# A change to a kernel

A Trainium2 kernel in Tile. Each change is traced through the code before it is run; then its result is given, and at the end why.

## The inputs

From the reference program:

~~~python
D_MODEL = 1024
BATCH = 1
SEQ = 256
DEPTH = 2
GRID_W = 64
CTX_LEN = 256
RMS_EPS = 1e-6
ROPE_BASE = 10000.0
FNET_GROUPS = 4
FNET_GROUP_DIM = 64
FNET_WIDTH = FNET_GROUPS * FNET_GROUP_DIM
NA_HEADS = 12
NA_HEAD_DIM = 64
NA_WIDTH = NA_HEADS * NA_HEAD_DIM
NA_KH = 8
NA_KW = 16
NA_KEYW = 2 * NA_KW
NA_NCB = GRID_W // NA_KW
AB_IN = FNET_WIDTH + 3 * NA_WIDTH
AB_OUT = FNET_WIDTH + NA_WIDTH
RET_HEADS = 4
RET_DK = D_MODEL // RET_HEADS
RET_DV = 2 * RET_DK
RET_QK = RET_HEADS * RET_DK
RET_V = RET_HEADS * RET_DV
RET_IN = 2 * RET_QK + 2 * RET_V
RET_CHUNK = 128
N_EXPERTS = 16
N_GROUPS = 4
EXPERTS_PER_GROUP = N_EXPERTS // N_GROUPS
TOP_K = 2
D_EXPERT = D_MODEL // 2
kernel_name = 'hybrid_fnet_natten_retnet_moe_dit'
_drawn_inputs = setup_inputs
def setup_inputs(seed: int = 0) -> dict:
    key = jax.random.key(seed)
    ks = jax.random.split(key, 20)
    n_even = (DEPTH + 1) // 2
    n_odd = DEPTH // 2
    def nrm(k, shape, scale):
        return jax.random.normal(k, shape, jnp.float32) * scale
    base_decay = -(5.0 + jnp.arange(RET_HEADS, dtype=jnp.float32)) * math.log(2.0)
    return {
        'x': nrm(ks[0], (BATCH, SEQ, D_MODEL), 1.0),
        'c': nrm(ks[1], (BATCH, D_MODEL), 1.0),
        'ctx': nrm(ks[2], (BATCH, CTX_LEN, D_MODEL), 1.0),
        'c_ctx': nrm(ks[3], (D_MODEL,), 1.0),
        'ada_w': nrm(ks[4], (DEPTH, D_MODEL, 6 * D_MODEL), 0.5 * D_MODEL ** -0.5),
        'ada_b': nrm(ks[5], (DEPTH, 6 * D_MODEL), 0.02),
        'norm_g': 1.0 + nrm(ks[6], (DEPTH, 2, D_MODEL), 0.02),
        'final_norm_g': 1.0 + nrm(ks[7], (D_MODEL,), 0.02),
        'mixab_w_in': nrm(ks[8], (n_even, D_MODEL, AB_IN), D_MODEL ** -0.5),
        'mixab_w_out': nrm(ks[9], (n_even, AB_OUT, D_MODEL), AB_OUT ** -0.5),
        'na_rpb': nrm(ks[10], (n_even, NA_HEADS, 2 * NA_KH - 1, 2 * NA_KW - 1), 0.1),
        'ret_w_in': nrm(ks[11], (n_odd, D_MODEL, RET_IN), D_MODEL ** -0.5),
        'ret_w_out': nrm(ks[12], (n_odd, RET_V, D_MODEL), RET_V ** -0.5),
        'ret_decay': base_decay[None, None, :] + nrm(ks[13], (n_odd, 2, RET_HEADS), 0.05),
        'router_w': nrm(ks[14], (D_MODEL, N_EXPERTS), D_MODEL ** -0.5),
        'router_b': nrm(ks[15], (N_EXPERTS,), 0.01),
        'moe_w1': nrm(ks[16], (DEPTH, N_EXPERTS, D_MODEL, D_EXPERT), D_MODEL ** -0.5),
        'moe_w3': nrm(ks[17], (DEPTH, N_EXPERTS, D_MODEL, D_EXPERT), D_MODEL ** -0.5),
        'moe_w2': nrm(ks[18], (DEPTH, N_EXPERTS, D_EXPERT, D_MODEL), D_EXPERT ** -0.5),
    }
def setup_inputs(seed=0):
    import zlib
    import numpy as np
    out = dict(_drawn_inputs(seed))
    spreads = {}
    factors = {'final_norm_g': 2.863, 'na_rpb': 8.0}
    for name, (base, spread) in spreads.items():
        noise = np.random.default_rng([zlib.crc32(name.encode()), seed]).standard_normal(out[name].shape)
        drawn = base * np.exp(spread * noise) if base else spread * noise
        out[name] = __import__('jax').numpy.asarray(drawn.astype(out[name].dtype))
    for name, factor in factors.items():
        out[name] = (out[name] * factor).astype(out[name].dtype)
    return out
~~~

## The kernel

This version passes the check below. Parts that the changes do not touch are left out, as marked.

~~~python
from contextlib import ExitStack
import numpy as np
import concourse.bass as bass
import concourse.tile as tile
from concourse import mybir
F32 = mybir.dt.float32
F32R = mybir.dt.float32r
BF = mybir.dt.bfloat16
I32 = mybir.dt.int32
AF = mybir.ActivationFunctionType
ALU = mybir.AluOpType
AX = mybir.AxisListType
PSUM = bass.MemoryType.PSUM
DRAM = bass.MemoryType.DRAM
D = 1024
EPS = 1e-6
NH = 12
NEG = -1.0e30
SH1, SC1, G1, SH2, SC2, G2 = range(6)
C_ID, C_W4, C_PIDX, C_SEL, C_P = 0, 128, 132, 133, 149
# ... lines 21 to 23 left out
C_W = C_CS + 512
def host_constants():
    cst = np.zeros((128, C_W), np.float32)
# ... lines 27 to 64 left out
class Net:
    def __init__(self, ctx, tc, A, out, stop=None, dbg=None):
        self.ctx, self.tc, self.nc, self.A, self.out = ctx, tc, tc.nc, A, out
# ... lines 68 to 73 left out
        self.sm = self.pool(ctx, "sm", 4)
        self.dram = self.pool(ctx, "dram", 1, space=DRAM)
        self.pre = {}
    def pool(self, es, name, bufs, **kw):
        if kw.get("space") != DRAM:
            kw.setdefault("reuse_waits", "tile")
        return es.enter_context(self.tc.tile_pool(name=name, bufs=bufs, **kw))
    def add_slots(self, es, name, n, side=None, late=False):
        p = self.pool(es, f"{name}{self.uid}", n, **({"side": side} if side else {}))
        self.uid += 1
        slots = self.ring[name]
# ... lines 85 to 88 left out
    def add_raw(self, es, n, late=False):
        self.add_slots(es, "raw", n, "right", late)
    def add_hl(self, es, n, side=None):
        self.add_slots(es, "hl", n, side)
    def next_slot(self, name):
        slots = self.ring[name]
# ... lines 95 to 101 left out
        name, idx, k0, kn, c0, cn = key
# ... lines 103 to 127 left out
    def weight(self, key, pool=0):
        if ("s", key) in self.pre:
            return self.pre.pop(("s", key))
        return self.split(self.load(key), pool)
    @staticmethod
    def wk(w, k, cs=slice(None)):
        n = w[0][0].shape[1]
        hi, lo = w[k // n]
        return hi[:, k % n, cs], lo[:, k % n, cs]
    def rsqrt(self, v):
        nc = self.nc
        n = v.shape[1]
        t = self.sm.tile([128, n], I32, tag="rs_t", name="rs_t")
        y = self.sm.tile([128, n], I32, tag="rs_y", name="rs_y")
        a = self.sm.tile([128, n], F32, tag="rs_a", name="rs_a")
        nc.vector.tensor_scalar(t, v.bitcast(I32), 1, None, ALU.logical_shift_right)
        nc.vector.tensor_scalar(y, t, -1.0, 1597463007.0, ALU.mult, ALU.add)
        yf = y.bitcast(F32)
        hv = self.sm.tile([128, n], F32, tag="rs_h", name="rs_h")
        nc.vector.tensor_scalar(hv, v, -0.5, None, ALU.mult)
        for _ in range(3):
            if n == 1:
                nc.vector.scalar_tensor_tensor(a, yf, hv, yf, ALU.mult, ALU.mult)
            else:
                nc.vector.tensor_tensor(a, yf, yf, ALU.mult)
                nc.vector.tensor_tensor(a, a, hv, ALU.mult)
            nc.vector.scalar_tensor_tensor(yf, a, 1.5, yf, ALU.add, ALU.mult)
        return yf
# ... lines 156 to 158 left out
        ss = self.sm.tile([128, n], F32, tag=f"rms_ss{n}", name="rms_ss")
# ... lines 160 to 163 left out
    def prologue(self):
        nc, A = self.nc, self.A
        c = self.const.tile([128, C_P], F32, name="cst")
        es = ExitStack()
# ... lines 168 to 171 left out
        self.cst = c
        self.ident = c[:, C_ID:C_ID + 128]
# ... lines 174 to 178 left out
        with self.tc.tile_pool(name="prop", bufs=1, space=PSUM, reuse_waits="tile") as p:
# ... lines 180 to 186 left out
        self.rb = self.const.tile([128, 16], F32, name="rb")
        nc.gpsimd.dma_start(self.rb, A["router_b"].partition_broadcast(128))
        nc.gpsimd.tensor_scalar(self.rb, self.rb, 0.5, None, ALU.add)
        self.sc = self.const.tile([128, 4, 4, 4], F32, name="sc")
        self.cb = self.const.tile([128, 3, 128], BF, name="cb")
# ... lines 192 to 198 left out
        nc, A = self.nc, self.A
        vec, ch = c // 2, c % 2
        scale = vec in (SC1, SC2)
# ... lines 202 to 206 left out
        ps = aps[0].tile([128, 512], F32, tag=aps[1], name="ada_ps")
# ... lines 208 to 223 left out
                tp = psp.tile([128, 512], F32, tag="tp", name="ada_tp")
# ... lines 225 to 234 left out
    def ada_step(self, aps, psp, n=1):
        for _ in range(n):
            if self.ada_q:
                self.ada_chunk(*self.ada_q.pop(0), aps, psp)
    def mod_bc(self, pool, layer, vec, i, tag="bc", bufs=None):
        t = pool.tile([128, D], F32, tag=tag, name=tag, bufs=bufs)
        self.nc.gpsimd.dma_start(t, self.modrow[layer, vec][i:i + 1].partition_broadcast(128))
        return t
    def mm3(self, out, lhs, rhs, first, last):
        (lh, ll), (rh, rl) = lhs, rhs
        mm = self.nc.tensor.matmul
        mm(out, lh, rh, start=first, stop=False)
        mm(out, lh, rl, start=False, stop=False)
        self.mm_last = mm(out, ll, rh, start=False, stop=last)
    def norm_scale(self, t, x):
        nc = self.nc
        ss = self.sm.tile([128, 2], F32, tag="r_ss", name="nss")
# ... lines 252 to 263 left out
        tk = slice(128 * (t % 2), 128 * (t % 2) + 128)
        for b0 in (0, 4):
            tp = psp.tile([128, 512], F32, tag="tp", name="nT")
# ... lines 267 to 282 left out
        nc, A, tc = self.nc, self.A, self.tc
# ... lines 284 to 305 left out
                            tp = psp.tile([128, 512], F32, tag="tp", name="nT")
# ... lines 307 to 357 left out
                    at = wa.tile([128, 4, 256], F32, name="at")
# ... lines 359 to 457 left out
                        tmp = wc.tile([128, 512], F32, tag="tmp", name="tmp", bufs=2)
# ... lines 459 to 521 left out
                tp = psp.tile([128, 512], F32, tag="tp", name="pT")
# ... lines 523 to 539 left out
    def decay_setup(self):
        nc, A = self.nc, self.A
        self.dmat = [self.dram.tile([128, 1024], F32, name=f"dmat{i}") for i in range(4)]
        with self.tc.tile_pool(name="dec", bufs=1, reuse_waits="tile", side="right") as s:
# ... lines 544 to 588 left out
    def transpose_split(self, src, blocks, hi, lo, psp, n=128):
        nc = self.nc
        for b0 in range(0, blocks, 4):
            tp = psp.tile([128, 512], F32, tag="tp", name="tsp")
            w = min(4, blocks - b0)
            for b in range(w):
                nc.tensor.transpose(tp[:, 128 * b:128 * b + 128], src[:, 128 * (b0 + b):128 * (b0 + b) + 128],
                                    self.ident)
            tv = tp.rearrange("p (b q) -> p b q", q=128)[:, 0:w]
            nc.scalar.activation(hi[:, b0:b0 + w], tv, AF.Copy)
# ... lines 599 to 604 stand in the diff
            hps = self.pool(es, f"moe_h{layer}", 2, space=PSUM)
            aps = self.pool(es, f"moe_a{layer}", 1, space=PSUM)
            fin = [self.ada_mm(1, c, (hps, "h"), psp) for c in self.fill]
            R = self.route(layer, NT, rp, psp)
            with self.tc.issue_after(R["dve"].ins):
# ... lines 610 to 652 stand in the diff
        self.xc = [xr.tile([128, 8, 256], F32R, name=f"r_xc{i}") for i in range(2)]
        self.kc = [xr.tile([128, 2, 256], F32R, name=f"r_kc{i}") for i in range(2)]
        self.v0 = xr.tile([128, 512], F32, name="r_v0")
        self.ret_wv = wv = [self.weight(("ret_w_in", (), 4 * i, 4, 2048, 512), 2) for i in range(2)]
        self.ret_w0 = w0 = self.weight(self.ret_keys(0)[0], 2)
        self.ada_q = [(1, c) for c in (4, 5, 6, 7, 8, 9)]
        hp = hps, "h"
        after = lambda i: self.tc.issue_after(i.ins)
        x = X["xg"]
        xms = lambda: ep.tile([128, 4, 128], F32, tag="g", name="xm")
        mm, add = self.combine(2, 15)
        last = self.norm_scale(2, x[0])
        with after(last):
            mm, add = self.combine(3, 15)
        last = self.norm_scale(3, x[1])
# ... lines 668 to 679 left out
        self.k_ctx(w0, hps.tile([128, 2, 256], F32, tag="h", name="k_ps"), slice(0, 256))
        self.ada_step(hp, psp)
    def vproj(self, ws, x, t, ps):
        tk = slice(128 * t, 128 * t + 128)
# ... lines 684 to 692 left out
        self.nc.scalar.activation(hi, src, AF.Copy, scale=scale)
# ... lines 694 to 699 left out
    def add_gated(self, t, n, ps, pool, tmp=None):
        nc, h = self.nc, self.h
        ns = slice(512 * n, 512 * n + 512)
# ... lines 703 to 706 left out
    def combine(self, t, e):
        X = self.X
        for n in range(2):
            ns = slice(512 * n, 512 * n + 512)
            acc = X["acc"].get((t, n))
            ps = X["psp"].tile([128, 512], F32, tag="tp", name="f_ps") if acc is None else acc
            e0 = X["done"][t]
            for k in range(e0, e + 1):
                S, yh, yl = X["y"][k]
                st = S[:, 128 * t:128 * t + 128]
                win = t not in X["at"]
                first = k == (e0 if win else 0)
                last = k == (e if win else 15)
                self.nc.tensor.matmul(ps, st, yh[:, ns], start=first, stop=False)
                mm = self.nc.tensor.matmul(ps, st, yl[:, ns], start=False, stop=last)
            if win and e < 15:
                f = self.facc[:, t, ns]
                if e0 == 0:
                    self.nc.vector.tensor_copy(f, ps)
                else:
                    self.nc.vector.tensor_tensor(f, f, ps, ALU.add)
            elif e == 15:
                add = self.add_gated(t, n, ps, X["ep"])
        X["done"][t] = e + 1
        return mm, (add if e == 15 else None)
    def route_setup(self, layer, NT, psp):
        nc = self.nc
        self.xd = self.dram.tile([128 * NT, D], F32, name=f"xd{layer}")
        self.rss, self.rr, self.rq, self.rf, self.xm = {}, {}, [], [], {}
# ... lines 736 to 740 left out
        ps = psp.tile([128, 512], F32, tag="tp", name="rb_ps")
# ... lines 742 to 746 left out
            pb = psp.tile([128, 512], F32, tag="tp", name="rb_bc")
            nc.tensor.matmul(pb[:, 0:16], self.ident[0:2, i:i + 1].to_broadcast([2, 128]), rows, start=True, stop=True)
            nc.vector.tensor_copy(self.rbm[i], pb[:, 0:16])
    def route_half(self, layer, wp, psp, xms=None, flush=False):
# ... lines 751 to 757 left out
    def route_part(self, layer, t, n, wp, psp, xms):
        nc = self.nc
        V = nc.vector
# ... lines 761 to 765 left out
        ns = slice(512 * n, 512 * n + 512)
        x = self.h[:, t, ns]
        xm, B2 = self.xm[t], self.B2
        st = self.st[t % len(self.st)][:, 128 * (t % 4):128 * (t % 4) + 128]
        tp = psp.tile([128, 512], F32, tag="tp", name="rT")
# ... lines 771 to 773 left out
        xT = wp.tile([128, 4, 128], F32, tag="xT2", name="xT2", bufs=2)
        nc.scalar.copy(xT, tp.rearrange("p (b q) -> p b q", q=128))
        ss = self.sm.tile([128, 2], F32, tag=f"rss{t}", name="rss", bufs=1) if n == 0 else self.rss[t]
        self.rss[t] = ss
        jk = wp.tile([128, 512], F32, tag="rjk", name="rjk", bufs=1)
        nc.scalar.activation(jk, x, AF.Square, accum_out=ss[:, n:n + 1])
# ... lines 780 to 784 left out
        def finish():
# ... lines 786 to 790 left out
            sc = self.sc[:, t].rearrange("p g l -> p (g l)")
            sp = wp.tile([128, 128], F32, tag="strips", name="strips", bufs=2)
            V.tensor_copy(sp, st)
            lg = psp.tile([128, 512], F32, tag="tp", name="lg")
            nc.tensor.matmul(lg[:, 0:16], sp, self.cst[:, C_SEL:C_SEL + 16], start=True, stop=True)
            V.scalar_tensor_tensor(sc, lg[:, 0:16], r, self.rbm[t // 2], ALU.mult, ALU.add)
            self.rt_act = nc.scalar.activation(sc, sc, AF.Tanh, scale=0.5)
            nc.scalar.activation(xm, xm, AF.Copy, scale=r)
# ... lines 799 to 804 stand in the diff
        R = {}
        sm = lambda name, shape, dt=F32: rp.tile(shape, dt, name=f"{name}_{layer}")
        sc = self.sc[:, 0:NT]
        G = [128, NT, 4, 4]
# ... lines 809 to 828 stand in the diff
        m2, o2 = first_max(b2, "b")
        V.tensor_tensor(m1, m1, m2, ALU.add)
        _, og = first_max(m1.rearrange("p (t g) -> p t g", g=4), "g")
        ogb = og[:, :, :, None].to_broadcast(G)
        of = sm("of", [128, 2, NT, 16])
# ... lines 834 to 836 left out
        sel = sm("sel", [128, NT + 1, 16], BF)
        V.memset(sel[:, NT], 0.0)
        V.tensor_tensor(sel[:, 0:NT], of[:, 0], of[:, 1], ALU.add)
        rk = psp.tile([128, 512], F32, tag="tp", name="rk")
# ... lines 841 to 845 left out
        rkv = rk[:, :n].rearrange("p (t e) -> p t e", e=16)
        va = sm("va", [128, 2, NT, 32], BF)
        vb = sm("vb", [128, 2, NT, 16], BF)
        for k in range(2):
            for t in range(NT):
# ... lines 851 to 859 stand in the diff
            V.tensor_tensor(t16[:, k], of[:, k], rkv[:, 0:NT], ALU.mult)
        V.tensor_reduce(rank, t16, AX.X, ALU.add)
        R.update(rank=rank, va=va, vb=vb)
        R["tok"] = sm("tok", [128, 16], I32)
        R["gw"] = sm("gw", [128, 16])
        oslot = [sm(f"os{i}", [128, 128], BF) for i in range(2 * NT)]
# ... lines 866 to 868 left out
        rkt = sm("rkt", [128, 1])
        V.tensor_reduce(rkt, rkv[:, NT], AX.X, ALU.max)
        R["ovf"] = sm("ovi", [128, 1], I32)
        V.tensor_scalar(R["ovf"], rkt, 128.0, None, ALU.is_gt)
        def weights():
            w = sm("wk", [128, 2, NT])
            one = sm("one", [128, NT])
            for k in range(2):
                V.tensor_tensor(t16[:, k], of[:, k], sc.rearrange("p t g l -> p t (g l)"), ALU.mult)
            V.tensor_reduce(w, t16, AX.X, ALU.add)
            V.tensor_tensor(one, w[:, 0], w[:, 1], ALU.add)
            V.reciprocal(one, one)
            for k in range(2):
                V.tensor_tensor(w[:, k], w[:, k], one, ALU.mult)
            wb = sm("wb", [128, 3, 2, NT], BF)
            for j in range(3):
                V.tensor_copy(wb[:, j], w)
                if j < 2:
                    V.tensor_tensor(w, w, wb[:, j], ALU.subtract)
            wv = R["wv"] = sm("wv", [128, 2, NT, 3, 16], BF)
            for j in range(3):
                V.tensor_tensor(wv[:, :, :, j], of, wb[:, j, :, :, None].to_broadcast([128, 2, NT, 16]), ALU.mult)
            return self.slot_weights(NT, R, psp, R["gw"], oslot)
# ... lines 892 to 894 left out
    def slots(self, NT, R, p, ps, tok, tk, oslot):
        nc = self.nc
        V = nc.vector
        tb = ps.tile([128, 512], F32, tag="tp", name="tb")
        i = 0
        for k in range(2):
            for t in range(NT):
                rk = R["rank"][:, k, t:t + 1]
                if p:
                    rs = self.sm.tile([128, 1], F32, tag="rshift", name="rshift")
                    V.tensor_scalar(rs, rk, -128.0 * p, None, ALU.add)
                    rk = rs
                V.tensor_scalar(oslot[i], self.cb[:, 2], rk, None, ALU.is_equal)
                nc.tensor.matmul(tb[:, 0:32], oslot[i], R["va"][:, k, t], start=(i == 0), stop=False)
                nc.tensor.matmul(tb[:, 0:16], oslot[i], R["vb"][:, k, t], start=False, stop=(i == 2 * NT - 1))
                i += 1
        V.tensor_copy(tk, tb[:, 16:32])
        V.scalar_tensor_tensor(tk, tk, 4194304.0, tb[:, 0:16], ALU.add, ALU.add)
        return V.tensor_copy(tok, tk)
    def slot_weights(self, NT, R, ps, gw, oslot):
        nc = self.nc
        tb = ps.tile([128, 512], F32, tag="tp", name="tbw")
# ... lines 917 to 923 left out
        nc.vector.tensor_tensor(gw, gw, tb[:, 16:32], ALU.add)
        return nc.vector.tensor_tensor(gw, gw, tb[:, 32:48], ALU.add)
    def gather(self, x, xd, idx, T):
        self.nc.gpsimd.indirect_dma_start(out=x, out_offset=None, in_=xd[:, :],
                                          in_offset=bass.IndirectOffsetOnAxis(ap=idx, axis=0),
# ... lines 929 to 964 stand in the diff
            self.gather(X["xg"][e % len(X["xg"])], self.xd, X["R"]["tok"][:, e:e + 1], X["T"])
    def e_tr(self, e):
        X = self.X
        if e < 16:
            xh, xl = X["xs"][e % 2]
            self.transpose_split(X["xg"][e % len(X["xg"])], 8, xh, xl, X["psp"])
    def e_hid(self, e, nm, half):
        X = self.X
        if e >= 16:
            return
        if half == 0:
            X["hs"][e, nm] = X["hps"].tile([128, 512], F32, tag="h", name="h_ps")
        xh, xl = X["xs"][e % 2]
        wt = self.weight((nm, (X["layer"], e), 4 * half, 4, 0, 512))
        for k in range(4):
            kk = 4 * half + k
            self.mm3(X["hs"][e, nm], (xh[:, kk], xl[:, kk]), self.wk(wt, k), kk == 0, kk == 7)
# ... lines 982 to 989 stand in the diff
        gw = R["gw"]
        self.e_hid(e, "moe_w1", 1)
        if 0 < e < 15:
            self.combine_prev(e)
        self.e_hid(e, "moe_w3", 0)
# ... lines 995 to 997 left out
        if e == 15:
            with self.tc.issue_after(self.mm_last.ins):
                self.combine_prev(e)
        g = ep.tile([128, 512], F32, tag="g", name="g")
        nc.scalar.activation(g, hs[e, "moe_w1"], AF.Silu)
        nc.vector.tensor_tensor(g, g, hs[e, "moe_w3"], ALU.mult)
# ... lines 1004 to 1010 stand in the diff
        self.e_hid(e + 1, "moe_w1", 0)
        S = ep.tile([128, T], F32R, tag="S", name="S", bufs=X["keep"])
        self.onehot(S, NT, R["tokf"][:, e:e + 1])
        yh = ep.tile([128, D], F32R, tag="yh", name="yh", bufs=X["keep"])
        yl = ep.tile([128, D], F32R, tag="yl", name="yl", bufs=X["keep"])
        X["y"][e] = S, yh, yl
        for n in range(2):
            ns = slice(512 * n, 512 * n + 512)
            wt = self.weight(("moe_w2", (layer, e), 0, 4, 512 * n, 512))
            ps = psp.tile([128, 512], F32, tag="tp", name="y_ps")
            for k in range(4):
                self.mm3(ps, (gh[:, k], gl[:, k]), self.wk(wt, k), k == 0, k == 3)
            nc.scalar.activation(yh[:, ns], ps, AF.Copy, scale=gw[:, e:e + 1])
            nc.vector.scalar_tensor_tensor(yl[:, ns], ps, gw[:, e:e + 1], yh[:, ns].bitcast(F32),
                                           ALU.mult, ALU.subtract)
    def overflow(self, rv, x, xT):
        nc, A, tc, X = self.nc, self.A, self.tc, self.X
# ... lines 1028 to 1035 stand in the diff
            tok, gw, tokf = small("ftok", I32), small("fgw"), small("ftokf")
            for p in range(1, NT):
                self.slots(NT, R, p, psp, tok, tokf, R["oslot"])
                self.slot_weights(NT, R, psp, gw, R["oslot"])
                for e in range(16):
# ... lines 1041 to 1043 left out
                        tp = psp.tile([128, 512], F32, tag="tp", name="ftp")
# ... lines 1045 to 1047 left out
                        ps = psp.tile([128, 512], F32, tag="tp", name="fh_ps")
# ... lines 1049 to 1056 left out
                        tp = psp.tile([128, 512], F32, tag="tp", name="ftp")
# ... lines 1058 to 1061 left out
                        ps = psp.tile([128, 512], F32, tag="tp", name="fy_ps")
# ... lines 1063 to 1067 left out
                    self.onehot(S, NT, tokf[:, e:e + 1])
                    for t in range(NT):
                        for n in range(2):
                            ps = psp.tile([128, 512], F32, tag="tp", name="ff_ps")
# ... lines 1072 to 1079 stand in the diff
        nc, A, tc = self.nc, self.A, self.tc
        h = self.h
        with ExitStack() as es:
            big = self.pool(es, "r_big", 1)
            psp = self.pool(es, "r_tp", 2, space=PSUM)
            xl = [big.tile([128, 8, 256], F32R, name=f"r_xl{i}") for i in range(2)]
            xs = [xl, self.xc]
            with ExitStack() as es1:
                ogp = self.pool(es1, "r_og", 1)
                og = ogp.tile([128, 2, 2048], F32, name="og")
# ... lines 1090 to 1110 left out
            with ExitStack() as es1:
# ... lines 1112 to 1116 left out
                for n in range(2):
# ... lines 1118 to 1128 left out
                    if n:
                        self.fill = (10, 11)
                        self.prefetch(self.ada_keys(1, self.fill))
                    self.route_half(1, wc, psp, xg[1:])
                    for t in range(2):
                        tmp = wc.tile([128, 512], F32, tag="tmp", name="tmp", bufs=2)
# ... lines 1135 to 1141 stand in the diff
        rope_t = wk.tile([128, 2, 2, 256], F32, name="ropet")
        nc.scalar.dma_start(rope_t, self.A["rope"].rearrange("p (c f q) -> p c f q", c=2, f=2))
        cos, sin = rope_t[:, 0], rope_t[:, 1]
        full, half = slice(0, 256), (slice(0, 64), slice(64, 128))
        def proj(ws, t, name):
            ps = mmp.tile([128, 512], F32, tag="mm", name=name)
            tk = slice(128 * (t % 2), 128 * (t % 2) + 128)
# ... lines 1149 to 1152 left out
        def weights(c0, pool=0):
            return [self.weight(("ret_w_in", (), 4 * i, 4, c0, 512), pool) for i in range(2)]
# ... lines 1155 to 1164 left out
        def vproj(ws, m, ps=None):
# ... lines 1166 to 1170 left out
        for hd in range(4):
# ... lines 1172 to 1222 left out
            for t in range(2):
# ... lines 1224 to 1229 left out
                jk = wk.tile([128, 512], F32, tag="rt", name="jk")
                nc.scalar.activation(jk, ot, AF.Square, accum_out=ss[:, t:t + 1])
            V.tensor_scalar(ss, ss, 1.0 / 512, EPS, ALU.mult, ALU.add)
            r = self.rsqrt(ss)
# ... lines 1234 to 1259 stand in the diff
    def build(self):
        self.prologue()
        self.mixer0()
        self.dump("h0", self.h)
        if self.stop == "h0":
            return
        self.ret_es = ExitStack()
        self.moe(0, 4)
        self.retention()
# ... lines 1269 to 1275 stand in the diff
    a = {k: np.asarray(v) for k, v in inputs.items()}
    for k, s in _SQUEEZE.items():
        a[k] = a[k].reshape(s)
    a["rpb"] = host_rpb(a.pop("na_rpb")[0])
# ... lines 1280 to 1290 left out
    A = {k: nc.dram_tensor("in_" + k, v.shape, mybir.dt.from_np(v.dtype), kind="ExternalInput").ap()
         for k, v in arrays.items()}
# ... lines 1293 to 1297 left out
~~~

## The check

Each version is built for the chip and then run in the instruction-level simulator with its race detector on. The run must end, and the outputs must be finite and agree with the reference within bounds. A version can fail by a data race, a semaphore race, a deadlock, NaN or inf, wrong values, a read of memory that it has not written, or a refusal by the build. The simulator fills memory that was never written with NaN and refuses most reads of bytes that still belong to an earlier tile. Tile gives a tile its slot at its first write; tiles of one tag take their slots in the order in which the code first writes them, while other ready work may be reordered; a deadlock over slots is found when the kernel is built. The race detector takes semaphore waits and drains, with what follows from them, as order. Queue order serves between TensorE's matmuls and transposes, except in the row-tile case below; on another engine it does not order a compute instruction's write after an earlier compute instruction's read, whatever the distance. It also counts as data races, when nothing orders them, two engines on one PSUM bank and 32-partition quadrant, reads included; two matmuls from different row tiles of one tiling mode into one bank and quadrant; and two Pool instructions in which different Q7 cores both read or both write the same 16 partitions, the cores being counted from each operand's start partition. A wait on an engine's compute instruction covers its earlier compute instructions. Most reads of SBUF or PSUM bytes last written under another tensor's name are refused, padding included.

## Change 1, to the kernel above

~~~diff
--- before.py
+++ after.py
@@ -599,6 +599,7 @@
             nc.vector.tensor_tensor(lo[:, b0:b0 + w], tv, hi[:, b0:b0 + w].bitcast(F32), ALU.subtract)
     def moe(self, layer, NT):
         nc = self.nc
+        assert layer == 0
         with ExitStack() as es:
             rp = self.pool(es, f"moe_r{layer}", 1)
             psp = self.pool(es, f"moe_tp{layer}", 2, space=PSUM)
@@ -610,43 +611,29 @@
                 for f in fin:
                     f()
             rv = nc.values_load(R["ovf"][0:1, 0:1], min_val=0, max_val=1)
-            if layer:
-                self.fg = rp.tile([128, D], F32, name="fng")
-                nc.gpsimd.dma_start(self.fg, self.A["final_norm_g"].partition_broadcast(128))
             self.g2 = [self.mod_bc(rp, layer, G2, i, tag=f"g2{i}") for i in range(NT // 2)]
             ep = self.pool(es, f"moe_e{layer}", 2)
             self.xs = [[ep.tile([128, 8, 128], F32R, name=f"{n}{i}", bufs=1) for n in ("xh", "xl")] for i in range(2)]
             self.facc = ep.tile([128, 2, D], F32, name="facc", bufs=1)
             last = R["dve"]
             after = lambda: (es2.enter_context(self.tc.issue_after(i.ins)) for i in (last, self.rt_act))
-            if layer:
-                self.select0(NT, R, ep, psp)
             with ExitStack() as es2:
                 list(after())
                 xg = self.experts_setup(layer, NT, R, ep, psp, hps, aps)
-                if layer:
-                    for e in range(1, len(xg)):
-                        self.e_gather(e)
-                    R["weights"]()
             self.overflow(rv, self.facc[:, 0], self.facc[:, 1])
             with ExitStack() as es2:
                 list(after())
-                if layer == 0:
-                    for e in range(len(xg)):
-                        self.e_gather(e)
-                    self.e_tr(0)
+                for e in range(len(xg)):
+                    self.e_gather(e)
+                self.e_tr(0)
                 self.e_gather(len(xg))
                 self.e_hid(0, "moe_w1", 0)
-                if layer == 0:
-                    R["weights"]()
+                R["weights"]()
                 self.expert(0)
             for e in range(1, 16):
                 self.expert(e)
             self.hx.close()
-            if layer == 0:
-                self.moe0_tail(ep, psp, hps)
-            else:
-                self.final()
+            self.moe0_tail(ep, psp, hps)
     def moe0_tail(self, ep, psp, hps):
         nc, X = self.nc, self.X
         xr = self.pool(self.ret_es, "r_ctx", 1, side="right")
@@ -799,6 +786,21 @@
             nc.gpsimd.tensor_tensor(xm, xm, B2, ALU.add)
             nc.gpsimd.dma_start(self.xd[128 * t:128 * t + 128], xm)
         return finish
+    def first_max(self, sm, v, tag):
+        V = self.nc.vector
+        w4 = self.cst[:, C_W4:C_W4 + 4]
+        if len(v.shape) == 4:
+            v = v.rearrange("p t g l -> p (t g) l")
+        n = v.shape[1]
+        m = sm("m" + tag, [128, n])
+        o = sm("o" + tag, [128, n, 4])
+        f = sm("f" + tag, [128, n])
+        V.tensor_reduce(m, v, AX.X, ALU.max)
+        V.tensor_tensor(o, v, m[:, :, None].to_broadcast([128, n, 4]), ALU.is_equal)
+        V.tensor_tensor(o, o, w4[:, None, :].to_broadcast([128, n, 4]), ALU.mult)
+        V.tensor_reduce(f, o, AX.X, ALU.max)
+        V.tensor_tensor(o, o, f[:, :, None].to_broadcast([128, n, 4]), ALU.is_equal)
+        return m, o
     def route(self, layer, NT, rp, psp):
         nc, cst = self.nc, self.cst
         V = nc.vector
@@ -809,20 +811,7 @@
         bi = sm("bi", G)
         V.scalar_tensor_tensor(bi.rearrange("p t g l -> p t (g l)"), sc.rearrange("p t g l -> p t (g l)"), 0.5,
                                self.rb[:, None, :].to_broadcast([128, NT, 16]), ALU.mult, ALU.add)
-        w4 = cst[:, C_W4:C_W4 + 4]
-        def first_max(v, tag):
-            if len(v.shape) == 4:
-                v = v.rearrange("p t g l -> p (t g) l")
-            n = v.shape[1]
-            m = sm("m" + tag, [128, n])
-            o = sm("o" + tag, [128, n, 4])
-            f = sm("f" + tag, [128, n])
-            V.tensor_reduce(m, v, AX.X, ALU.max)
-            V.tensor_tensor(o, v, m[:, :, None].to_broadcast([128, n, 4]), ALU.is_equal)
-            V.tensor_tensor(o, o, w4[:, None, :].to_broadcast([128, n, 4]), ALU.mult)
-            V.tensor_reduce(f, o, AX.X, ALU.max)
-            V.tensor_tensor(o, o, f[:, :, None].to_broadcast([128, n, 4]), ALU.is_equal)
-            return m, o
+        first_max = lambda v, tag: self.first_max(sm, v, tag)
         m1, o1 = first_max(bi, "a")
         b2 = sm("b2", [128, NT * 4, 4])
         V.scalar_tensor_tensor(b2, o1, -1.0e9, bi.rearrange("p t g l -> p (t g) l"), ALU.mult, ALU.add)
@@ -851,9 +840,6 @@
                 V.tensor_scalar(va[:, k, t, 0:16], of[:, k, t], 128.0 * t, None, ALU.mult)
         V.tensor_scalar(va[:, :, :, 16:32], of, -4194304.0, None, ALU.mult)
         V.tensor_scalar(vb, of, cst[:, C_PIDX:C_PIDX + 1], None, ALU.mult)
-        if layer:
-            R["rs0"] = sm("rs0", [128, NT])
-            V.scalar_tensor_tensor(R["rs0"], rkv[:, 0:NT, 0], 1.0, sel[:, 0:NT, 0], ALU.add, ALU.mult)
         t16 = sm("t16", [128, 2, NT, 16])
         rank = sm("rank", [128, 2, NT])
         for k in range(2):
@@ -929,36 +915,19 @@
                                           bounds_check=T - 1, oob_is_err=False)
     def experts_setup(self, layer, NT, R, ep, psp, hps, aps):
         nc = self.nc
-        xg = self.xg if layer else [ep.tile([128, D], F32, name=f"xg{i}", bufs=1) for i in range(2)]
+        xg = [ep.tile([128, D], F32, name=f"xg{i}", bufs=1) for i in range(2)]
         xs = self.xs
         self.X = dict(layer=layer, NT=NT, T=128 * NT, R=R, ep=ep, psp=psp, hps=hps, aps=aps, xg=xg, xs=xs, hs={},
                       y={}, done=[0] * NT, keep=2)
-        self.X["at"] = at = (0, 1) if layer else (2, 3)
+        self.X["at"] = at = (2, 3)
         self.X["acc"] = {(t, n): aps.tile([128, 512], F32, name=f"acc{t}{n}") for t in at for n in range(2)}
         for e in range(len(xg)):
-            if layer == 0 or e == 0:
-                nc.gpsimd.memset(xg[e], 0.0)
+            nc.gpsimd.memset(xg[e], 0.0)
         self.iota = ep.tile([128, 128 * NT], F32, name="iota", bufs=1)
         for t in range(NT):
             nc.gpsimd.tensor_scalar(self.iota[:, 128 * t:128 * t + 128], self.cb[:, 2],
                                     128.0 * t, None, ALU.add)
         return xg
-    def select0(self, NT, R, ep, psp):
-        nc = self.nc
-        xh, xl = self.xs[0]
-        P = self.facc[:, 0, 0:128 * NT].rearrange("p (t s) -> p t s", s=128)
-        for t in range(NT):
-            nc.vector.tensor_scalar(P[:, t], self.cb[:, 2], 1.0, R["rs0"][:, t:t + 1], ALU.add, ALU.is_equal)
-        for b0 in (0, 4):
-            tp = psp.tile([128, 512], F32, tag="tp", name="sel_ps")
-            for b in range(4):
-                for t in range(NT):
-                    nc.tensor.matmul(tp[:, 128 * b:128 * b + 128],
-                                     self.xm[t][:, 128 * (b0 + b):128 * (b0 + b) + 128], P[:, t],
-                                     start=(t == 0), stop=(t == NT - 1))
-            tv = tp.rearrange("p (b q) -> p b q", q=128)
-            nc.scalar.activation(xh[:, b0:b0 + 4], tv, AF.Copy)
-            nc.vector.tensor_tensor(xl[:, b0:b0 + 4], tv, xh[:, b0:b0 + 4].bitcast(F32), ALU.subtract)
     def e_gather(self, e):
         X = self.X
         if e < 16:
@@ -982,8 +951,7 @@
     def combine_prev(self, e):
         for t in self.X["at"]:
             self.combine(t, e - 1)
-        if self.X["layer"] == 0:
-            self.combine((e - 1) % 2, e - 1)
+        self.combine((e - 1) % 2, e - 1)
     def expert(self, e):
         nc, X = self.nc, self.X
         layer, NT, ep, psp, hs, R, T = (X[k] for k in ("layer", "NT", "ep", "psp", "hs", "R", "T"))
@@ -1004,7 +972,7 @@
         gh = ep.tile([128, 4, 128], F32R, tag="gh", name="gh")
         gl = ep.tile([128, 4, 128], F32R, tag="gl", name="gl")
         self.transpose_split(g, 4, gh, gl, psp)
-        if layer == 0 and e == 15:
+        if e == 15:
             for t in range(2):
                 for n in range(2):
                     self.add_gated(t, n, self.facc[:, t, 512 * n:512 * n + 512], ep)
@@ -1028,8 +996,7 @@
         layer, NT, T, R, ep, psp = (X[k] for k in ("layer", "NT", "T", "R", "ep", "psp"))
         xT = xT.rearrange("p (b q) -> p b q", q=128)
         with tc.If(rv > 0):
-            if layer == 0:
-                R["weights"]()
+            R["weights"]()
             fg = ep.tile([128, 512], F32, tag="g", name="fg")
             fw = ep.tile([128, 512], F32, tag="g", name="fw")
             small = lambda n, dt=F32: self.sm.tile([128, 16], dt, tag=n, name=n, bufs=1)
@@ -1072,8 +1039,7 @@
                             nc.tensor.matmul(ps, S[:, 128 * t:128 * t + 128], x[:, 512 * n:512 * n + 512],
                                              start=True, stop=True)
                             self.add_gated(t, n, ps, ep, fw)
-            if layer == 0:
-                self.slots(NT, R, 0, psp, tok, tokf, R["oslot"])
+            self.slots(NT, R, 0, psp, tok, tokf, R["oslot"])
     def ret_keys(self, hd):
         return [("ret_w_in", (), 0, 8, c0 + 256 * hd, 256) for c0 in (1024, 0)]
     def retention(self):
@@ -1135,7 +1101,10 @@
                         nc.vector.tensor_tensor(tmp, ps[t], gb[:, ns], ALU.mult)
                         nc.vector.tensor_tensor(h[:, t, ns], h[:, t, ns], tmp, ALU.add)
                         self.rq.append((t, n))
+                self.hd = self.dram.tile([256, D], F32, name="hd")
                 self.route_half(1, wc, psp, xg[1:], flush=True)
+                for t in range(2):
+                    nc.sync.dma_start(self.hd[128 * t:128 * t + 128], h[:, t])
     def ret_heads(self, wk, mmp, sp, psp, aps, xs, og):
         nc, h = self.nc, self.h
         V = nc.vector
@@ -1234,26 +1203,273 @@
             for t in range(2):
                 ot = og[:, t, 512 * hd:512 * hd + 512]
                 V.scalar_tensor_tensor(ot, ot, r[:, t:t + 1], gt[:, t], ALU.mult, ALU.mult)
-    def final(self):
+    def route1(self, NT, rp, psp):
+        nc = self.nc
+        V = nc.vector
+        R = {}
+        sm = lambda name, shape, dt=F32: rp.tile(shape, dt, name=f"{name}_1")
+        first_max = lambda v, tag: self.first_max(sm, v, tag)
+        sc = self.sc[:, 0:NT]
+        flat = lambda v: v.rearrange("p t g l -> p t (g l)")
+        G = [128, NT, 4, 4]
+        bi = sm("bi", G)
+        V.scalar_tensor_tensor(flat(bi), flat(sc), 0.5, self.rb[:, None, :].to_broadcast([128, NT, 16]),
+                               ALU.mult, ALU.add)
+        m1, o1 = first_max(bi, "a")
+        b2 = sm("b2", [128, NT * 4, 4])
+        V.scalar_tensor_tensor(b2, o1, -1.0e9, bi.rearrange("p t g l -> p (t g) l"), ALU.mult, ALU.add)
+        m2, o2 = first_max(b2, "b")
+        V.tensor_tensor(m1, m1, m2, ALU.add)
+        _, og = first_max(m1.rearrange("p (t g) -> p t g", g=4), "g")
+        sel = sm("sel", [128, NT + 1, 4], BF)
+        V.memset(sel[:, NT], 0.0)
+        V.tensor_copy(sel[:, 0:NT], og)
+        rk = psp.tile([128, 512], F32, tag="tp", name="rk")
+        n = 4 * (NT + 1)
+        nc.tensor.matmul(rk[:, :n], self.cb[:, 0], sel.rearrange("p t e -> p (t e)"), start=True, stop=False)
+        for t in range(NT):
+            nc.tensor.matmul(rk[:, 4 * (t + 1):n], self.cb[:, 1], sel[:, t:t + 1].to_broadcast([128, NT - t, 4]),
+                             start=False, stop=(t == NT - 1))
+        rkv = rk[:, :n].rearrange("p (t e) -> p t e", e=4)
+        va = R["va"] = sm("va", [128, NT, 8], BF)
+        vb = R["vb"] = sm("vb", [128, NT, 4], BF)
+        for t in range(NT):
+            V.tensor_scalar(va[:, t, 0:4], og[:, t], 128.0 * t, None, ALU.mult)
+        V.tensor_scalar(va[:, :, 4:8], og, -4194304.0, None, ALU.mult)
+        V.tensor_scalar(vb, og, self.cst[:, C_PIDX:C_PIDX + 1], None, ALU.mult)
+        R["rs0"] = sm("rs0", [128, NT])
+        V.scalar_tensor_tensor(R["rs0"], rkv[:, 0:NT, 0], 1.0, og[:, :, 0], ALU.add, ALU.mult)
+        t4 = sm("t4", [128, NT, 4])
+        rank = R["rank"] = sm("rank", [128, NT])
+        V.tensor_tensor(t4, og, rkv[:, 0:NT], ALU.mult)
+        V.tensor_reduce(rank, t4, AX.X, ALU.add)
+        R["tok"], R["tokf"] = sm("tok", [128, 4], I32), sm("tokf", [128, 4])
+        R["gw"] = sm("gw", [128, 16])
+        R["oslot"] = [sm(f"os{i}", [128, 128], BF) for i in range(NT)]
+        R["dve"] = self.slots1(NT, R, 0, psp, R["tok"], R["tokf"])
+        rkt = sm("rkt", [128, 1])
+        V.tensor_reduce(rkt, rkv[:, NT], AX.X, ALU.max)
+        R["ovf"] = sm("ovi", [128, 1], I32)
+        V.tensor_scalar(R["ovf"], rkt, 128.0, None, ALU.is_gt)
+        V.tensor_scalar(sc, sc, 0.5, 0.5, ALU.mult, ALU.add)
+        def weights():
+            ogb = og[:, :, :, None].to_broadcast(G)
+            of = sm("of", [128, 2, NT, 16])
+            t16 = sm("t16", [128, 2, NT, 16])
+            w = sm("wk", [128, 2, NT])
+            one = sm("one", [128, NT])
+            for k, o in enumerate((o1, o2)):
+                V.tensor_tensor(of[:, k].rearrange("p t (g l) -> p t g l", l=4),
+                                o.rearrange("p (t g) l -> p t g l", g=4), ogb, ALU.mult)
+                V.tensor_tensor(t16[:, k], of[:, k], flat(sc), ALU.mult)
+            V.tensor_reduce(w, t16, AX.X, ALU.add)
+            V.tensor_tensor(one, w[:, 0], w[:, 1], ALU.add)
+            V.reciprocal(one, one)
+            for k in range(2):
+                V.tensor_tensor(t16[:, k], t16[:, k], one[:, :, None].to_broadcast([128, NT, 16]), ALU.mult)
+            V.tensor_tensor(t16[:, 0], t16[:, 0], t16[:, 1], ALU.add)
+            gd = t16[:, 0]
+            wb = R["wb"] = sm("wb", [128, NT, 3, 16], BF)
+            for j in range(3):
+                V.tensor_copy(wb[:, :, j], gd)
+                if j < 2:
+                    V.tensor_tensor(gd, gd, wb[:, :, j], ALU.subtract)
+            return self.slot_weights1(NT, R, psp, R["gw"])
+        R["weights"] = weights
+        return R
+    def slots1(self, NT, R, p, psp, tok, tk):
+        nc = self.nc
+        V = nc.vector
+        tb = psp.tile([128, 512], F32, tag="tp", name="tb")
+        for t in range(NT):
+            rk = R["rank"][:, t:t + 1]
+            if p:
+                rs = self.sm.tile([128, 1], F32, tag="rshift", name="rshift")
+                V.tensor_scalar(rs, rk, -128.0 * p, None, ALU.add)
+                rk = rs
+            o = R["oslot"][t]
+            V.tensor_scalar(o, self.cb[:, 2], rk, None, ALU.is_equal)
+            nc.tensor.matmul(tb[:, 0:8], o, R["va"][:, t], start=(t == 0), stop=False)
+            nc.tensor.matmul(tb[:, 0:4], o, R["vb"][:, t], start=False, stop=(t == NT - 1))
+        V.tensor_copy(tk, tb[:, 4:8])
+        V.scalar_tensor_tensor(tk, tk, 4194304.0, tb[:, 0:4], ALU.add, ALU.add)
+        return V.tensor_copy(tok, tk)
+    def slot_weights1(self, NT, R, psp, gw):
+        nc = self.nc
+        tb = psp.tile([128, 512], F32, tag="tp", name="tbw")
+        for t in range(NT):
+            nc.tensor.matmul(tb[:, 0:48], R["oslot"][t], R["wb"][:, t].rearrange("p j e -> p (j e)"),
+                             start=(t == 0), stop=(t == NT - 1))
+        nc.vector.tensor_copy(gw, tb[:, 0:16])
+        nc.vector.tensor_tensor(gw, gw, tb[:, 16:32], ALU.add)
+        return nc.vector.tensor_tensor(gw, gw, tb[:, 32:48], ALU.add)
+    def select_group0(self, NT, R, P, psp):
+        nc = self.nc
+        xh, xl = self.xs[0]
+        for t in range(NT):
+            nc.vector.tensor_scalar(P[:, t], self.cb[:, 2], 1.0, R["rs0"][:, t:t + 1], ALU.add, ALU.is_equal)
+        for b0 in (0, 4):
+            tp = psp.tile([128, 512], F32, tag="tp", name="sel_ps")
+            for b in range(4):
+                for t in range(NT):
+                    nc.tensor.matmul(tp[:, 128 * b:128 * b + 128],
+                                     self.xm[t][:, 128 * (b0 + b):128 * (b0 + b) + 128], P[:, t],
+                                     start=(t == 0), stop=(t == NT - 1))
+            tv = tp.rearrange("p (b q) -> p b q", q=128)
+            nc.scalar.activation(xh[:, b0:b0 + 4], tv, AF.Copy)
+            nc.vector.tensor_tensor(xl[:, b0:b0 + 4], tv, xh[:, b0:b0 + 4].bitcast(F32), ALU.subtract)
+    def moe1(self):
+        nc = self.nc
+        NT = 2
+        with ExitStack() as es:
+            rp = self.pool(es, "moe_r1", 1)
+            psp = self.pool(es, "moe_tp1", 3, space=PSUM)
+            hps = self.pool(es, "moe_h1", 3, space=PSUM)
+            fin = [self.ada_mm(1, c, (hps, "h"), psp) for c in self.fill]
+            R = self.route1(NT, rp, psp)
+            with self.tc.issue_after(R["dve"].ins):
+                for f in fin:
+                    f()
+            rv = nc.values_load(R["ovf"][0:1, 0:1], min_val=0, max_val=1)
+            self.fg = rp.tile([128, D], F32, name="fng")
+            nc.gpsimd.dma_start(self.fg, self.A["final_norm_g"].partition_broadcast(128))
+            self.g2 = [self.mod_bc(rp, 1, G2, 0, tag="g20")]
+            yps = self.pool(es, "moe_y1", 1, space=PSUM)
+            ep = self.pool(es, "moe_e1", 2)
+            self.xs = [[ep.tile([128, 8, 128], F32R, name=f"{n}{i}", bufs=1) for n in ("xh", "xl")] for i in range(2)]
+            scr = ep.tile([128, 2, D], F32, name="scr", bufs=1)
+            hg = [ep.tile([128, D], F32, name=f"hg{i}", bufs=1) for i in range(4)]
+            last = R["dve"]
+            after = lambda: (es2.enter_context(self.tc.issue_after(i.ins)) for i in (last, self.rt_act))
+            self.select_group0(NT, R, scr[:, 0, 0:128 * NT].rearrange("p (t s) -> p t s", s=128), psp)
+            xg = self.xg
+            self.X = X = dict(layer=1, NT=NT, T=128 * NT, R=R, ep=ep, psp=psp, hps=hps, yps=yps, xg=xg, xs=self.xs,
+                              hs={}, hg=hg, ss=ep.tile([128, 4, 2], F32, name="oss", bufs=1))
+            with ExitStack() as es2:
+                list(after())
+                nc.gpsimd.memset(xg[0], 0.0)
+                for t in hg:
+                    nc.gpsimd.memset(t, 0.0)
+                R["weights"]()
+            self.overflow1(rv, scr)
+            with ExitStack() as es2:
+                list(after())
+                for g in range(1, 4):
+                    self.gather(xg[g - 1], self.xd, R["tok"][:, g:g + 1], 256)
+                for g in range(4):
+                    self.gather(hg[g], self.hd, R["tok"][:, g:g + 1], 256)
+                self.e_hid(0, "moe_w1", 0)
+                self.expert1(0)
+            for e in range(1, 16):
+                self.expert1(e)
+            self.hx.close()
+    def expert1(self, e):
+        nc, X = self.nc, self.X
+        ep, psp, hs, R = (X[k] for k in ("ep", "psp", "hs", "R"))
+        grp, j = e // 4, e % 4
+        self.e_hid(e, "moe_w1", 1)
+        self.e_hid(e, "moe_w3", 0)
+        if j == 2 and grp < 3:
+            xh, xl = X["xs"][(grp + 1) % 2]
+            self.transpose_split(X["xg"][grp], 8, xh, xl, psp)
+        self.e_hid(e, "moe_w3", 1)
+        g = ep.tile([128, 512], F32, tag="g", name="g")
+        nc.scalar.activation(g, hs[e, "moe_w1"], AF.Silu)
+        nc.vector.scalar_tensor_tensor(g, hs[e, "moe_w3"], R["gw"][:, e:e + 1], g, ALU.mult, ALU.mult)
+        gh = ep.tile([128, 4, 128], F32R, tag="gh", name="gh")
+        gl = ep.tile([128, 4, 128], F32R, tag="gl", name="gl")
+        self.transpose_split(g, 4, gh, gl, psp)
+        self.e_hid(e + 1, "moe_w1", 0)
+        if e == 13:
+            self.out_norm(0, 3)
+        if j == 0:
+            X["y"] = [X["yps"].tile([128, 512], F32, tag=f"y{n}", name=f"y{n}") for n in range(2)]
+        for n in range(2):
+            wt = self.weight(("moe_w2", (1, e), 0, 4, 512 * n, 512))
+            for k in range(4):
+                self.mm3(X["y"][n], (gh[:, k], gl[:, k]), self.wk(wt, k), j + k == 0, j + k == 6)
+            if j == 3:
+                self.out_half(grp, n)
+        if e == 15:
+            self.out_norm(3, 4)
+    def out_half(self, grp, n):
         nc, X = self.nc, self.X
         V = nc.vector
-        ss = [self.sm.tile([128, 2], F32, tag=f"fss{t}", name="fss", bufs=1) for t in range(2)]
-        o = X["xg"]
-        for t in range(2):
-            self.combine(t, 15)
-        nc.gpsimd.tensor_tensor(o[2], self.h[:, 0], self.fg, ALU.mult)
-        for t in range(2):
-            for n in range(2):
-                ns = slice(512 * n, 512 * n + 512)
-                nc.scalar.activation(o[t][:, ns], self.h[:, t, ns], AF.Square, accum_out=ss[t][:, n:n + 1])
-            V.tensor_scalar(ss[t][:, 0:1], ss[t][:, 0:1], 1.0 / D, EPS, ALU.mult, ALU.add)
-            V.scalar_tensor_tensor(ss[t][:, 0:1], ss[t][:, 1:2], 1.0 / D, ss[t][:, 0:1], ALU.mult, ALU.add)
-            r = self.rsqrt(ss[t][:, 0:1])
-            if t == 0:
-                nc.scalar.activation(o[t], o[2], AF.Copy, scale=r)
-            else:
-                V.scalar_tensor_tensor(o[t], self.h[:, t], r, self.fg, ALU.mult, ALU.mult)
-            (nc.sync, nc.scalar)[t].dma_start(self.out[128 * t:128 * t + 128], o[t])
+        ns = slice(512 * n, 512 * n + 512)
+        hg = X["hg"][grp][:, ns]
+        tmp = X["ep"].tile([128, 512], F32, tag="g", name="ytmp")
+        V.tensor_tensor(tmp, X["y"][n], self.g2[0][:, ns], ALU.mult)
+        V.tensor_tensor(hg, hg, tmp, ALU.add)
+        nc.scalar.activation(tmp, hg, AF.Square, accum_out=X["ss"][:, grp, n:n + 1])
+        if grp == 3 and n:
+            X["hf"] = X["ep"].tile([128, 512], F32, tag="g", name="hf")
+            V.tensor_tensor(X["hf"], hg, self.fg[:, ns], ALU.mult)
+    def out_norm(self, g0, g1):
+        nc, X, R = self.nc, self.X, self.X["R"]
+        V = nc.vector
+        v = self.sm.tile([128, g1 - g0], F32, tag="oss1", name="oss1", bufs=2)
+        V.tensor_tensor(v, X["ss"][:, g0:g1, 0], X["ss"][:, g0:g1, 1], ALU.add)
+        V.tensor_scalar(v, v, 1.0 / D, EPS, ALU.mult, ALU.add)
+        r = self.rsqrt(v)
+        for g in range(g0, g1):
+            hg, rg = X["hg"][g], r[:, g - g0:g - g0 + 1]
+            w = 512 if g == 3 else D
+            V.scalar_tensor_tensor(hg[:, 0:w], hg[:, 0:w], rg, self.fg[:, 0:w], ALU.mult, ALU.mult)
+            if g == 3:
+                nc.scalar.activation(hg[:, w:], X["hf"], AF.Copy, scale=rg)
+            self.scatter_out(hg, R["tok"][:, g:g + 1])
+    def scatter_out(self, x, idx):
+        self.nc.gpsimd.indirect_dma_start(out=self.out[:, :], out_offset=bass.IndirectOffsetOnAxis(ap=idx, axis=0),
+                                          in_=x, in_offset=None, bounds_check=255, oob_is_err=False)
+    def overflow1(self, rv, scr):
+        nc, A, tc, X = self.nc, self.A, self.tc, self.X
+        V = nc.vector
+        NT, R, ep, psp, xg, hg = (X[k] for k in ("NT", "R", "ep", "psp", "xg", "hg"))
+        x, ya, gT, hr = xg[0], xg[1], xg[2][:, 0:512].rearrange("p (b q) -> p b q", q=128), hg[0]
+        xT = scr[:, 1].rearrange("p (b q) -> p b q", q=128)
+        with tc.If(rv > 0):
+            fg = ep.tile([128, 512], F32, tag="g", name="fg")
+            fw = ep.tile([128, 512], F32, tag="g", name="fw")
+            small = lambda n, w, dt=F32: self.sm.tile([128, w], dt, tag=n, name=n, bufs=1)
+            tok, gw, tokf = small("ftok", 16, I32)[:, 0:4], small("fgw", 16), small("ftokf", 16)[:, 0:4]
+            ss = small("fss", 1)
+            self.slots1(NT, R, 1, psp, tok, tokf)
+            self.slot_weights1(NT, R, psp, gw)
+            def transposed(out, src, nb):
+                for b in range(nb):
+                    tp = psp.tile([128, 512], F32, tag="tp", name="ftp")
+                    nc.tensor.transpose(tp[:, 0:128], src[:, 128 * b:128 * b + 128], self.ident)
+                    V.tensor_copy(out[:, b], tp[:, 0:128])
+            def product(lhs, nk, w):
+                ps = psp.tile([128, 512], F32, tag="tp", name="f_ps")
+                for k in range(nk):
+                    nc.gpsimd.dma_start(fw, w(k))
+                    nc.tensor.matmul(ps, lhs[:, k], fw, start=(k == 0), stop=(k == nk - 1))
+                return ps
+            for g in range(4):
+                nc.gpsimd.memset(x, 0.0)
+                nc.gpsimd.memset(hr, 0.0)
+                nc.gpsimd.memset(ya, 0.0)
+                self.gather(x, self.xd, tok[:, g:g + 1], 256)
+                self.gather(hr, self.hd, tok[:, g:g + 1], 256)
+                transposed(xT, x, 8)
+                for e in range(4 * g, 4 * g + 4):
+                    nc.scalar.activation(fg, product(xT, 8, lambda k: A["moe_w1"][1, e, 128 * k:128 * k + 128]),
+                                         AF.Silu)
+                    ps = product(xT, 8, lambda k: A["moe_w3"][1, e, 128 * k:128 * k + 128])
+                    V.scalar_tensor_tensor(fg, ps, gw[:, e:e + 1], fg, ALU.mult, ALU.mult)
+                    transposed(gT, fg, 4)
+                    for n in range(2):
+                        ns = slice(512 * n, 512 * n + 512)
+                        ps = product(gT, 4, lambda k: A["moe_w2"][1, e, 128 * k:128 * k + 128, ns])
+                        V.tensor_tensor(ya[:, ns], ya[:, ns], ps, ALU.add)
+                V.tensor_tensor(ya, ya, self.g2[0], ALU.mult)
+                V.tensor_tensor(hr, hr, ya, ALU.add)
+                nc.scalar.activation(ya, hr, AF.Square, accum_out=ss)
+                V.tensor_scalar(ss, ss, 1.0 / D, EPS, ALU.mult, ALU.add)
+                r = self.rsqrt(ss)
+                V.scalar_tensor_tensor(hr, hr, r, self.fg, ALU.mult, ALU.mult)
+                self.scatter_out(hr, tok[:, g:g + 1])
     def dump(self, name, view):
         if name in self.dbg:
             self.nc.sync.dma_start(self.dbg[name], view)
@@ -1269,7 +1485,7 @@
         self.dump("h2", self.h[:, 0:2])
         if self.stop == "h2":
             return
-        self.moe(1, 2)
+        self.moe1()
 _SQUEEZE = {"x": (256, D), "ctx": (256, D), "mixab_w_in": (D, 2560), "mixab_w_out": (D, D),
             "ret_w_in": (D, 6144), "ret_w_out": (2048, D), "ret_decay": (2, 4)}
 def host_arrays(inputs):
~~~

### Trace

1. The diff, hunk by hunk.
 - `moe`: asserts layer 0 and loses its layer-1 arms. The gather, transpose and weight order for layer 0 is unchanged.
 - `first_max` becomes a method taking `sm`. `route` keeps a lambda with the old name and loses `rs0`.
 - `experts_setup`: `xg`, `at=(2,3)` and the memsets are fixed to layer 0. `select0` is removed.
 - `combine_prev`, `expert` and `overflow` lose their layer tests.
 - Retention's end: a DRAM tile `hd` [256,1024], written from `h` by two sync DMAs.
 - `final` is removed. `route1`, `slots1`, `slot_weights1`, `select_group0`, `moe1`, `expert1`, `out_half`, `out_norm`, `scatter_out` and `overflow1` are added. They use PSUM pools `moe_tp1`, `moe_h1` and `moe_y1`, and SBUF tiles `xh0/xl0/xh1/xl1`, `scr`, `hg0..3` and `oss`.
 - `build` calls `self.moe1()`.

2. Layer 0. Does a removed arm change it? `moe(0, 4)` took the `layer == 0` arm everywhere. `xg` stays at two tiles, `at` stays (2,3), and both tiles are still cleared. `first_max` computes the same sequence with `w4` from `self.cst`. In `overflow` the final `self.slots(NT, R, 0, ...)` stays. Layer 0 is unchanged.

3. PSUM banks in `moe1`. `moe_tp1` has 3 with tag `tp`, `moe_h1` has 3 with tag `h`, and `moe_y1` has bufs 1 with tags `y0` and `y1`, so 2. The sum is 8 of the 8 banks the Trainium skill's PSUM page gives. Each tile is [128,512] F32 = 2048 bytes, one bank. It fits, provided that retention's pools are closed.

4. SBUF. New: `hg` 4 x 4096 = 16384 bytes per partition. Gone: `S` 2 x 1024, `yh` and `yl` 2 x 4096 each, and `iota` 1024, so 19456 bytes. `scr` replaces `facc` at 8192 bytes each. `oslot` falls from 4 to 2 tiles. Growth is not a concern here.

5. Router shapes in `route1`. `sel` is [128,3,4], so n = 12. The first matmul writes `rk[:, :12]` with start. For t=0 the range is 4:12, with a [128,2,4] operand; for t=1 it is 8:12, with [128,1,4]. Both counts agree (8 and 4). `rkv[:, NT]` is the total per group. `va[:, t]` has 8 columns: 0:4 hold 128t and 4:8 hold -4194304. In `slots1`, `tb[:, 0:8]` receives `va` and `tb[:, 0:4]` adds `vb`. `tk = tb[4:8] + 4194304 + tb[0:4]` yields the token index for an occupied slot and 4194304 for an empty one. That exceeds `bounds_check` 255, so the row is skipped. The slot arithmetic is right.

6. Accumulation flags in `moe_w2`: `mm3(..., j + k == 0, j + k == 6)`. With j in 0..3 and k in 0..3, the sum is 0 only at (0,0) and 6 only at (3,3). The start flag goes to the first matmul of the group of four experts, so the zero region is cleared once, and `y0` and `y1` lie in different banks. At the next `j == 0` a new `y0` waits for the old tile's reads in `out_half`, which the code writes earlier. No slot cycle arises there.

7. Are the `hg` and `xg` rows defined? All four `hg` are memset to 0.0 before the gathers, and `xg[0]` is memset. `xg[1]` and `xg[2]` serve as `xm` storage through `self.route_half(1, wc, psp, xg[1:], flush=True)`, so they hold finite rows where a gather skips. `select_group0` reads `self.xm[t]` before those gathers in code order, and Tile makes the later write wait.

8. The activations feeding the experts. Who writes each `xs` pair?
 - `select_group0` has `xh, xl = self.xs[0]`, so it writes pair 0 with group 0's tokens.
 - `expert1` has `if j == 2 and grp < 3: xh, xl = X["xs"][(grp + 1) % 2]`. That writes pair 1 at e = 2 (group 1), pair 0 at e = 6 (group 2) and pair 1 at e = 10 (group 3).
 So the layout intended is one pair per group, chosen by `(e // 4) % 2`.

9. Who reads them? Its line reads `xh, xl = X["xs"][e % 2]`. Running the calls:
 - Before `expert1(0)`: `e_hid(0, "moe_w1", 0)` reads pair 0. Right.
 - Inside `expert1(0)`: `e_hid(0, "moe_w1", 1)` and both `moe_w3` halves read pair 0. Right.
 - Still in `expert1(0)`: `self.e_hid(e + 1, "moe_w1", 0)` has e = 1, which reads pair 1, `xh1[:, 0..3]` and `xl1[:, 0..3]`.
 Pair 1's first write in the code is `transpose_split` inside `expert1(2)`.

10. Could something else fill pair 1 first? `self.xs` is made anew in `moe1` from pool `moe_e1`, under names `xh1` and `xl1`, so layer 0's tiles of the same names do not count. `overflow1` uses `xg[0..2]`, `scr` and `hg[0]` and never `xs`; it is also under `tc.If(rv > 0)`. The memsets cover `xg[0]` and `hg`. `transpose_split(g, 4, gh, gl, psp)` writes `gh` and `gl`. Nothing writes pair 1. The scheduler cannot cure this by moving the write forward: the read precedes it in the code, so the write is ordered after the read.

11. The effect further on. At e = 1 all four `e_hid` halves use pair 1 unwritten. From e = 3 on, pair 1 holds group 1's rows while expert 3 belongs to group 0, so `hs` would belong to the wrong tokens. At e = 4, group 1, pair 0 with group 0's tokens is read. Even with finite bytes at e = 1 the values would be wrong, but the unwritten read is met first.

12. Remaining places. `rsqrt` on [128,3] takes the `n != 1` branch, which is printed. In `out_half`, tag `g` has 2 slots; at grp 3, n = 1, `hf` follows two `ytmp` tiles whose readers precede it. `out_norm(3, 4)` reads `hf` afterwards. The scatters use distinct rows for distinct tokens, and empty slots are skipped, as the Trainium skill's DMA page requires unique indices within one DMA. `hd` is written by sync DMAs before the gathers read it through the tile. None of these comes ahead of step 9.

13. Weighing. The fault in step 9 does not depend on the schedule or on the inputs: the first matmuls of expert 1 read `xh1` and `xl1`, to which no instruction has written. The bytes are either never written or still another tile's. Wrong group selection (step 11) stands behind it. The forecast is a read of unwritten memory, found when expert 1's first hidden matmul runs or when its tile is resolved.

Verdict before the run: it reads memory that it has not written, or goes out of bounds (chance of passing: 3 in 100).

### Result

The version read memory that it had not written, or went out of bounds.

~~~text
RuntimeError: Attempt to read data for sbuf tensor xh1_16243 (id: 1520) accessed memory that's potentially conflicting with
  - g1_15646 (line 240, 
~~~

## Trying a fix

Step 9 found this fault: `xh1_16243` is the `xh1` that it names, and `g1_15646` (line 240) is the earlier tile whose bytes lie there; the message is cut after that. The repair must make `e_hid` pick the pair by group in layer 1, leaving layer 0's `e % 2`.

~~~diff
--- before.py
+++ after.py
@@ -944,5 +944,5 @@
         if half == 0:
             X["hs"][e, nm] = X["hps"].tile([128, 512], F32, tag="h", name="h_ps")
-        xh, xl = X["xs"][e % 2]
+        xh, xl = X["xs"][(e // 4 if X["layer"] else e) % 2]
         wt = self.weight((nm, (X["layer"], e), 4 * half, 4, 0, 512))
         for k in range(4):
~~~

Experts 0 to 3 now read pair 0, 4 to 7 pair 1, 8 to 11 pair 0 and 12 to 15 pair 1. The transposes at experts 2, 6 and 10 fill the other pair before its first reader, the early `moe_w1` half of experts 4, 8 and 12. No tile or slot is added. What the first fault may hide is in the row scatters to `self.out` or the combined group sums; both read correctly, so a pass is likely. Chance of passing: 83 in 100.

The patched version passed the check.

The run confirms that choosing the pair by group removes the unwritten read and that outputs agree with the reference; the patched version was not run on a chip. The patch cures the fault: expert 1 now reads the written pair 0. It gives up neither an overlap nor a part of the change, and the printed code shows no other place to mend. The pass does not show that `overflow1` ever ran its body.

## Why change 1 failed

The rule that decides the case is the check's: most reads of never-written memory, or of bytes that still belong to an earlier tile, are refused, this matmul's among them. Before the change every expert had its own rows. `e_tr` wrote `X["xs"][e % 2]` with the same index as the reader in `e_hid`, and for layer 1's expert 0 `select0` wrote pair 0, which `e_hid` reads at e = 0. The calls of `e_tr` for the later experts are in left-out lines; that version passed the check.

A chip would be harmed too (not run): expert 1 would multiply stale bytes, and expert 4 would multiply group 0's tokens.

The trace in hindsight. Steps 8 to 10 decided it, and the result answers step 13's alternatives: the bytes still carried another tile's name. Step 11's second fault, the wrong group's rows, is real in the code and is gone from the patched version through the same index; no run showed it separately. Recounted: 8 banks, 19456 bytes, n = 12, and the flags at sums 0 and 6 all hold. Step 3 rested on retention's pools being closed, and step 7 on left-out lines of `route_half` for the use of `xg[1:]`; the patched version's pass leaves no failure from either.

To carry over. When a change makes one staged buffer serve a group of iterations, list every unchanged helper that picks that buffer by iteration index. Run writer and reader indices side by side for the first iterations, including any call made for e + 1.
